# A change to a kernel

A Trainium2 kernel in raw Bass. Each change is traced through the code before it is run; then its result is given, and at the end why.

## The inputs

From the reference program:

~~~python
D_MODEL = 1024
BATCH = 1
SEQ = 256
DEPTH = 2
BLOCK = 128
MLA_HEADS = 8
MLA_NOPE = 64
MLA_ROPE = 32
MLA_V = 64
MLA_Q_RANK = 256
MLA_KV_RANK = 128
ROPE_BASE = 10000.0
CONV_CH = 256
CONV_GROUPS = 4
CONV_WIDTH = 31
SWA_HEADS = 4
SWA_KV_HEADS = 2
SWA_HEAD_DIM = 64
WINDOW = 128
MLA_OUT = MLA_HEADS * MLA_V
SWA_OUT = SWA_HEADS * SWA_HEAD_DIM
D_MIX = MLA_OUT + CONV_CH + SWA_OUT
IN_SPLITS = (MLA_Q_RANK, MLA_KV_RANK, MLA_ROPE, 2 * CONV_CH,
             SWA_HEADS * SWA_HEAD_DIM, SWA_KV_HEADS * SWA_HEAD_DIM, SWA_KV_HEADS * SWA_HEAD_DIM)
D_IN = 256 + 128 + 32 + 512 + 256 + 128 + 128
N_SUBKEYS = 128
N_EXPERTS = N_SUBKEYS * N_SUBKEYS
PEER_HEADS = 8
PEER_QDIM = 256
PEER_TOPK = 16
DN_ALPHA = (2 * DEPTH) ** 0.25
DN_BETA = (8 * DEPTH) ** -0.25
EPS = 1e-6
ADA_SCALE = 0.1
kernel_name = "hybrid_mla_conformer_swa_peer_deepnorm"
_drawn_inputs = setup_inputs
def setup_inputs(seed: int = 0) -> dict:
    key = jax.random.key(seed)
    ks = jax.random.split(key, 32)
    f32 = jnp.float32
    L, D = DEPTH, D_MODEL
    def nrm(k, shape, scale):
        return jax.random.normal(k, shape, f32) * scale
    def gain(k, shape):
        return 1.0 + 0.02 * jax.random.normal(k, shape, f32)
    return {
        "x": nrm(ks[0], (BATCH, SEQ, D), 1.0),
        "c": nrm(ks[1], (BATCH, D), 1.0),
        "w_ada": nrm(ks[2], (L, D, 6 * D), ADA_SCALE * D ** -0.5),
        "b_ada": nrm(ks[3], (L, 6 * D), 0.02),
        "w_in": nrm(ks[4], (L, D, D_IN), D ** -0.5),
        "g_q": gain(ks[5], (L, MLA_Q_RANK)),
        "w_uq": nrm(ks[6], (L, MLA_Q_RANK, MLA_HEADS * (MLA_NOPE + MLA_ROPE)), MLA_Q_RANK ** -0.5),
        "g_kv": gain(ks[7], (L, MLA_KV_RANK)),
        "w_ukv": nrm(ks[8], (L, MLA_KV_RANK, MLA_HEADS * (MLA_NOPE + MLA_V)), MLA_KV_RANK ** -0.5),
        "w_dw": nrm(ks[9], (L, CONV_WIDTH, CONV_CH), CONV_WIDTH ** -0.5),
        "b_dw": nrm(ks[10], (L, CONV_CH), 0.02),
        "g_conv": gain(ks[11], (L, CONV_CH)),
        "b_conv": nrm(ks[12], (L, CONV_CH), 0.02),
        "w_pw": nrm(ks[13], (L, CONV_CH, CONV_CH), CONV_CH ** -0.5),
        "b_pw": nrm(ks[14], (L, CONV_CH), 0.02),
        "sinks": nrm(ks[15], (L, SWA_HEADS), 1.0),
        "w_o": nrm(ks[16], (L, D_MIX, D), DN_BETA * D_MIX ** -0.5),
        "g_ln1": gain(ks[17], (L, D)),
        "b_ln1": nrm(ks[18], (L, D), 0.02),
        "w_pq": nrm(ks[19], (L, D, PEER_HEADS * PEER_QDIM), D ** -0.5),
        "sub_keys": nrm(ks[20], (L, PEER_HEADS, 2, N_SUBKEYS, PEER_QDIM // 2), (PEER_QDIM // 2) ** -0.5),
        "u_tab": nrm(ks[21], (L, N_EXPERTS, D), D ** -0.5),
        "v_tab": nrm(ks[22], (L, N_EXPERTS, D), DN_BETA),
        "g_ln2": gain(ks[23], (L, D)),
        "b_ln2": nrm(ks[24], (L, D), 0.02),
    }
def setup_inputs(seed=0):
    import zlib
    import numpy as np
    out = dict(_drawn_inputs(seed))
    spreads = {}
    factors = {'g_q': 4.278, 'g_kv': 3.329, 'g_conv': 2.699, 'b_conv': 3.123, 'sinks': 5.752}
    for name, (base, spread) in spreads.items():
        noise = np.random.default_rng([zlib.crc32(name.encode()), seed]).standard_normal(out[name].shape)
        drawn = base * np.exp(spread * noise) if base else spread * noise
        out[name] = __import__('jax').numpy.asarray(drawn.astype(out[name].dtype))
    for name, factor in factors.items():
        out[name] = (out[name] * factor).astype(out[name].dtype)
    return out
~~~

## The kernel

This version passes the check below. Parts that the changes do not touch are left out, as marked.

~~~python
import concourse.bass as bass
from concourse import mybir
from concourse.alu_op_type import AluOpType as ALU
from contextlib import ExitStack
F32 = mybir.dt.float32
U32 = mybir.dt.uint32
ACT = mybir.ActivationFunctionType
AX = mybir.AxisListType
P = 128
LAYERS = 2
D = 1024
SEQ = 256
TB = SEQ // P
KC = D // P
Q_RANK, KV_RANK, ROPE, CONV, TAPS = 256, 128, 32, 256, 31
MH, NOPE, MV = 8, 64, 64
QK = NOPE + ROPE
SH, SKV, SD = 4, 2, 64
AH = MH + SH
O_CQ, O_CKV, O_KR, O_CONV = 0, 256, 384, 416
O_QS, O_KS, O_VS = 928, 1184, 1312
D_IN = 1440
PROJ_N = D_IN // 3
CC = CONV // P
PAD = TAPS - 1
PH, PK, TOPK, NSUB = 8, 128, 16, 128
NEXP = NSUB * NSUB
GROUPS = PH * TB
ADA_N = 6 * D // GROUPS
# ... lines 30 to 44 left out
C_ONES = C_IOTA + NCAND
# ... lines 46 to 49 left out
SPAN = 4
# ... lines 51 to 56 left out
ADA_C = ADA_N // P
ADA_FIRST = 6
COLS_B = 6 * KC
GT1_ROW, SC2_ROW, SH2_ROW, GT2_ROW = range(4)
TICK = [None]
def hold(eng, sem, value):
    eng.wait_ge(sem, value)
    if not isinstance(value, int):
        eng.sem_inc(TICK[0], 1)
class Chain:
# ... lines 67 to 71 left out
    def sync(self):
        hold(self.eng, self.sem, self.base + self.n)
# ... lines 74 to 87 left out
def build(nc, x, c, w_ada, b_ada, w_in, g_q, w_uq, g_kv, w_ukv, w_dw, b_dw, g_conv, b_conv, w_pw,
          b_pw, sinks, w_o, g_ln1, b_ln1, w_pq, sub_keys, u_tab, v_tab, g_ln2, b_ln2, consts, out):
    ctx = ExitStack()
    with ctx:
        def sb(name, shape, dt=F32):
            return ctx.enter_context(nc.sbuf_tensor(name, shape, dt))
        cst = sb("cst", [P, C_END])
        win = sb("win", [P, KC * D_IN])
        ring = sb("ring", [P, UR + VR, D])
        wo = sb("wo", [P, KC * D])
        wpq = sb("wpq", [P, 2, KC * 2 * PK])
        mods = sb("mods", [P, 4, D])
# ... lines 100 to 106 stand in the diff
        skT = sb("skT", [P, 2 * PH, NSUB])
        ccol = sb("ccol", [P, KC])
# ... lines 109 to 111 left out
        wdT = sb("wdT", [P, CC, TAPS])
# ... lines 113 to 147 left out
        ones_col = cst[:, C_ONES:C_ONES + 1]
# ... lines 149 to 151 left out
        def view(t, lo, *shape):
            n = 1
            for d in shape:
                n *= d
            ap = t[:, lo:lo + n]
            if len(shape) == 2:
                return ap.rearrange("p (a b) -> p a b", a=shape[0])
            if len(shape) == 3:
                return ap.rearrange("p (a b c) -> p a b c", a=shape[0], b=shape[1])
            return ap
        def rows(ap, parts, shape):
            return ap[0:parts].rearrange("p (a b) -> p a b", a=shape)
        def over(ap, n):
            return ap.unsqueeze(1).to_broadcast([P, n, ap.shape[1]])
        def each(ap, n):
# ... lines 167 to 172 stand in the diff
        wuq = view(small, 0, 2, MH * QK)
        wukv = view(small, 1536, MH * (NOPE + MV))
        wpw = view(small, 2560, CC, CONV)
        rr = ring[:, :, :].rearrange("p s n -> p (s n)")
        proj = view(rr, 0, TB, D_IN)
        qrows = [view(rr, 2880 + t * MH * QK, MH, QK) for t in range(TB)]
        krows = [view(rr, 4416 + t * MH * QK, MH, QK) for t in range(TB)]
        vrows = [view(rr, 5952 + t * MH * MV, MH, MV) for t in range(TB)]
        pT = view(rr, 2880, AH, 2, P)
# ... lines 182 to 186 left out
        S = view(win, 5632, AH, 2 * P)
# ... lines 188 to 190 left out
        cqT = view(win, 10300, 2, SEQ)
        ckvT = view(win, 10812, SEQ)
        wdraw = view(win, 11068, CONV)
        orow, oT = h, hT
        hnT = cacc
        sk_raw = view(win, 0, 2 * PH, PK)
        eq = view(junk, 0, TOPK // 2, NCAND)
        pb = [ctx.enter_context(nc.psum_tensor(f"pb{i}", [P, 512], F32)) for i in range(8)]
        Y = [(pb[0], pb[1]), (pb[2], pb[3])]
# ... lines 200 to 217 stand in the diff
        conv_col_made conv_act conv_pw_made conv_pw_out sc_made mask_out max_ready exp_out pT_made
        pT_out o_made o_out oT_made oT_out mix_made ln1_done h2_ready h2T_made h2T_out sk_made sk_out
# ... lines 220 to 223 left out
        TICK[0] = s["tick"]
        first_in = [ctx.enter_context(nc.semaphore(f"first_in{i}")) for i in range(ADA_FIRST)]
# ... lines 226 to 229 left out
        v_flat = v_tab.rearrange("l e d -> (l e) d")
        @block.sync
# ... lines 232 to 241 stand in the diff
                sp.dma_start(wukv, w_ukv[l]).then_inc(got, 16)
                sp.dma_start(wpw, w_pw[l].rearrange("(k p) n -> p k n", p=P)).then_inc(got, 16)
                sp.dma_start(cols[:, 0:2], g_q[l].rearrange("(k p) -> p k", p=P), allow_slow_non_contiguous=True).then_inc(got, 16)
                sp.dma_start(cols[:, 2:3], g_kv[l].rearrange("(k p) -> p k", p=P), allow_slow_non_contiguous=True).then_inc(got, 16)
                for j, w in enumerate((b_dw, g_conv, b_conv, b_pw)):
                    sp.dma_start(cols[:, 3 + 2 * j:5 + 2 * j], w[l].rearrange("(k p) -> p k", p=P),
                                 allow_slow_non_contiguous=True).then_inc(got, 16)
                sp.dma_start(sinkb[:, :], sinks[l:l + 1, :].to_broadcast([P, SH])).then_inc(got, 16)
            def wpq_load(l, hd):
                src = w_pq[l].rearrange("(k p) n -> p k n", p=P)[:, :, hd * 2 * PK:(hd + 1) * 2 * PK]
                sp.dma_start(wpq_w[hd % 2], src).then_inc(s[f"wpq_in{hd % 2}"], 16)
            def ln_load(l, gain, offset):
                for j, w in enumerate((gain, offset)):
                    sp.dma_start(lnr[:, j, :], w[l:l + 1, :].to_broadcast([P, D])).then_inc(s["ln_in"], 16)
            sp.dma_start(raw_b, b_ada.rearrange("l (j p) -> (l j) p", p=P)).then_inc(s["rows_in"], 16)
            for j, w in enumerate((g_ln1, b_ln1, g_ln2, b_ln2)):
                n = LAYERS * KC
                sp.dma_start(raw_ln[j * n:(j + 1) * n, :], w.rearrange("l (k p) -> (l k) p", p=P)
                             ).then_inc(s["rows_in"], 16)
            def chunk_load(i):
# ... lines 262 to 267 stand in the diff
            sp.wait_ge(s["terms_ready"], 3)
            sp.dma_start(win_w, w_in[0].rearrange("(k p) n -> p k n", p=P)).then_inc(s["win_in"], 16)
# ... lines 270 to 321 stand in the diff
                sp.wait_ge(s["ln2_done"], TB * (LAYERS - 1) + t + 1)
                sp.dma_start(out[0, t * P:(t + 1) * P, :], xs[:, t, :]).then_inc(s["out_stored"], 16)
            sp.wait_ge(s["out_stored"], 16 * TB)
        @block.gpsimd
        def _(pool):
            asked = gained = 0
            def reciprocal_roots(lo, n, times):
                nonlocal asked
                for _ in range(times):
                    asked += 1
# ... lines 332 to 337 stand in the diff
                gained += 1
# ... lines 339 to 345 stand in the diff
                for t in range(TB):
                    pool.wait_ge(s["h2_ready"], TB * l + t + 1)
                    pool.wait_ge(s["h2T_made"], 4 * l + 2 * (t + 1))
                    gain_and_offset(t, s["ln1_done"])
                def gather_u(i, t, k):
                    hold(pool, s["u_used"], i * TOPK + (U_TURN * l + k + 1))
                    nc.gpsimd.indirect_dma_start(
                        out=ring[:, k % UR, :], out_offset=None, in_=u_flat,
                        in_offset=bass.IndirectOffsetOnAxis(ap=uidx[:, t, k:k + 1], axis=0)
# ... lines 355 to 370 left out
                pool.wait_ge(s["idx_ready"], GROUPS * l + 1)
# ... lines 372 to 374 left out
                reciprocal_roots(13, 1, TB)
                if l + 1 < LAYERS:
# ... lines 377 to 379 left out
                        gain_and_offset(t, s["ln2_done"])
        @block.scalar
# ... lines 382 to 401 stand in the diff
            nb, nl = LAYERS * COLS_B, 4 * LAYERS * KC
            copy(colT[:, 0:nb], pb[0][:, 0:nb])
            copy(colT[:, nb:nb + nl], pb[1][:, 0:nl]).then_inc(s["cols_out"], 1)
            sums_out(0)
            for l in range(LAYERS):
                act.wait_ge(s["cols_ready"], 1 if l == 0 else l + 2)
# ... lines 408 to 424 left out
                for t in range(TB):
                    cut = slice(t * P, (t + 1) * P)
                    act.wait_ge(s["sw_made"], 4 * l + 2 * t + 1)
                    copy(qsT[0:SD, :, cut], rows(pb[4 + 2 * t], SD, 4)).then_inc(s["sw_out"], 1)
                    act.wait_ge(s["sw_made"], 4 * l + 2 * t + 2)
                    copy(ksT[0:SD, :, cut], rows(pb[5 + 2 * t][:, 0:2 * P], SD, 2)).then_inc(s["sw_out"], 1)
                for t in range(TB):
                    cut = slice(t * P, (t + 1) * P)
# ... lines 433 to 438 left out
                copy(hc[:, :, PAD:PAD + SEQ], rows(pb[0], P, 2)).then_inc(s["conv_in_out"], 1)
                act.wait_ge(s["wd_made"], l + 1)
                copy(wdT[:, :, :], rows(pb[1][:, 0:2 * P], P, 2)[:, :, 0:TAPS]).then_inc(s["wd_out"], 1)
                for t in range(TB):
                    bank = pb[4:8] if t == 0 else pb[0:4]
# ... lines 444 to 447 left out
                    for n in range(2):
                        act.wait_ge(s["qkv_made"], 8 * l + 4 * t + n + 3)
                        kv = rows(bank[2 + n], P, 4)
                        copy(krows[t][:, 4 * n:4 * n + 4, 0:NOPE], kv[:, :, 0:NOPE]).then_inc(s["qkv_out"], 1)
                        copy(vrows[t][:, 4 * n:4 * n + 4, :], kv[:, :, NOPE:NOPE + MV]).then_inc(s["qkv_out"], 1)
                if l == 0:
                    sums_out(2)
                for t in range(TB):
                    bank = pb[4:8] if t == 0 else pb[0:4]
                    for n in range(4):
                        act.wait_ge(s["hq_made"], 8 * l + 4 * t + n + 1)
                        to = (qTh, kTh)[n // 2]
                        copy(to[0:QK, 4 * (n % 2):4 * (n % 2) + 4, t * P:(t + 1) * P], rows(bank[n], QK, 4)
                             ).then_inc(s["hq_out"], 1)
                for t in range(TB):
# ... lines 463 to 468 stand in the diff
                        e = f(S[:, a, lo:2 * P], S[:, a, lo:2 * P], ACT.Exp, bias=nmax[:, a:a + 1],
                              scale=MLA_SCALE if a < MH else SWA_SCALE, accum_out=rsum[:, a:a + 1])
                    e.then_inc(s["exp_out"], 1)
                    for n in range(3 if t == 0 else 6):
                        act.wait_ge(s["pT_made"], 9 * l + 3 * t + n + 1)
                        if t == 0:
                            copy(pT[:, 4 * n:4 * n + 4, 1, :], rows(pb[n], P, 4)).then_inc(s["pT_out"], 1)
# ... lines 476 to 479 left out
                for b in range(4):
                    act.wait_ge(s["oT_made"], 4 * l + b + 1)
                    t, n = b // 2, b % 2
                    cut = slice(t * P, (t + 1) * P)
# ... lines 484 to 496 left out
                e.then_inc(s["conv_pw_out"], 1)
# ... lines 498 to 503 stand in the diff
                def query_out(g):
                    hold(act, s["q_made"], g + (GROUPS * l + 1))
                    copy(qrow[:, :], Q_BANK[:, 0:2 * PK]).then_inc(s["q_out"], 1)
                    hold(act, s["qT_made"], g + (GROUPS * l + 1))
                    copy(qT2[:, :, :], rows(QS_BANK[:, 0:2 * P], P, 2)).then_inc(s["qT_out"], 1)
                def scores_out(g, t):
                    hold(act, s["s_made"], g + (GROUPS * l + 1))
                    copy(sc[:, t, :, :], rows(QS_BANK[:, 2 * P:4 * P], P, 2)).then_inc(s["s_out"], 1)
# ... lines 512 to 524 left out
                def body(it, i, j, last):
                    t = j % TB
                    hold(act, s["coef_ready"], i + (GROUPS * l + 1))
                    asks = not (last and j + 3 >= SPAN)
# ... lines 529 to 532 left out
                    if asks:
                        hold(act, s["idx_ready"], i + (GROUPS * l + 2))
                        scores_out(i + 3, (j + 3) % TB)
                    diagonals(i, t, (13,))
# ... lines 537 to 544 stand in the diff
                    t = g % TB
                    if g < TB:
                        for half in range(2):
                            act.wait_ge(s["h2T_made"], 4 * l + 2 * t + half + 1)
                            for k in range(4):
                                kk = 4 * half + k
                                e = f(hT[:, kk, t * P:(t + 1) * P], pb[2 * t + half][:, k * P:(k + 1) * P],
# ... lines 552 to 554 left out
                    if g == 2:
                        act.wait_ge(s["idx_ready"], GROUPS * l + 1)
                    scores_out(g, t)
                rows_out(l, GT2_ROW, ADA_BANK)
# ... lines 559 to 564 stand in the diff
            v = nc.vector
            chain = Chain(dve, s["dve_chain"])
            roots = [0]
            def layer_norm(t, src_bank, gate, done):
                xt, ht = xs[:, t, :], h[:, t, :]
                for n in range(2):
                    cut = slice(n * 512, (n + 1) * 512)
                    chain(v.scalar_tensor_tensor(ht[:, cut], gate[:, cut], 1.0, src_bank[n][:, :],
# ... lines 573 to 583 left out
            def gain_and_offset(to, t, gain, offset, done):
                chain(v.tensor_tensor(to[:, t, :], xs[:, t, :], gain, ALU.mult))
                chain.sync()
                v.tensor_tensor(to[:, t, :], to[:, t, :], offset, ALU.add).then_inc(done, 1)
# ... lines 588 to 591 left out
            def ln_cols(which, l):
                lo = LAYERS * COLS_B + (which * LAYERS + l) * KC
# ... lines 594 to 602 left out
            def norm_stats(src, n):
# ... lines 604 to 609 left out
                v.tensor_scalar(stat[:, 13:14], stat[:, 13:14], EPS, None, ALU.add).then_inc(s["var_ready"], 1)
                roots[0] += 1
                dve.wait_ge(s["root_out"], roots[0])
            def terms(i):
                if i < ADA_FIRST:
                    dve.wait_ge(first_in[i], 16)
                else:
                    dve.wait_ge(s[f"ada_in{i % 2}"], 16 * ((i - ADA_FIRST) // 2 + 1))
                if i >= 4:
                    dve.wait_ge(s["ada_made"], i - 3)
                w, place = ada_tile(i), terms_place(i)
                for k in range(KC):
                    if k == 0:
                        e = v.tensor_scalar(place, w[:, k, :], ccol[:, k:k + 1], None, ALU.mult)
                    else:
                        chain.sync()
                        e = v.scalar_tensor_tensor(place, w[:, k, :], ccol[:, k:k + 1], place, ALU.mult, ALU.add)
                    if k < KC - 1:
                        chain(e)
                    else:
                        e.then_inc(s["terms_ready"], 1)
            dve.wait_ge(s["consts_in"], 16)
            dve.wait_ge(s["cs_ready"], 1)
            for i in range(ADA_FIRST):
                terms(i)
# ... lines 635 to 641 stand in the diff
                    dve.wait_ge(s["cols_ready"], 1)
                for t in range(TB):
                    dve.wait_ge(s["hT_made"], 4 * l + 2 * t + 2)
                    for k in range(4, KC):
                        e = v.tensor_scalar(hT[:, k, t * P:(t + 1) * P], pb[2 * t + 1][:, (k - 4) * P:(k - 3) * P],
                                            mcol(l, SC1, k), mcol(l, SH1, k), ALU.mult, ALU.add)
# ... lines 648 to 682 left out
                a_ = proj[:, :, O_CONV:O_CONV + CONV]
# ... lines 684 to 688 left out
                half = ROPE // 2
                for t in range(TB):
# ... lines 691 to 711 left out
                    v.tensor_tensor(q2, tmp[2], tmp[3], ALU.add).then_inc(s["rope_ready"], 1)
                    dve.wait_ge(s["rope_ready"], TB * l + t + 1)
                def taps(k0, k1):
                    for k in range(k0, k1):
                        for n in range(CC):
                            src = hc[:, n, k:k + SEQ]
                            if k == 0:
                                chain(v.tensor_scalar(cacc[:, n, :], src, wdT[:, n, 0:1], cols[:, 3 + n:4 + n],
                                                      ALU.mult, ALU.add))
                            else:
                                chain(v.scalar_tensor_tensor(cacc[:, n, :], src, wdT[:, n, k:k + 1],
                                                             cacc[:, n, :], ALU.mult, ALU.add))
                        chain.sync()
# ... lines 725 to 731 stand in the diff
                    for n in range(3 if t == 0 else 6):
                        dve.wait_ge(s["sc_made"], 9 * l + 3 * t + n + 1)
                        if t == 0:
                            e = v.tensor_tensor(S[:, 4 * n:4 * n + 4, P:2 * P], rows(pb[n], P, 4),
                                                over(own_mask, 4), ALU.add)
# ... lines 737 to 744 left out
                    chain(v.tensor_scalar(nmax[:, 0:MH], rowmax[:, 0:MH], -MLA_SCALE, None, ALU.mult))
                    chain(v.scalar_tensor_tensor(rowmax[:, MH:AH], rowmax[:, MH:AH], SWA_SCALE, sinkb[:, :],
                                                 ALU.mult, ALU.max))
                    chain.sync()
# ... lines 749 to 757 stand in the diff
                    chain(v.reciprocal(rinv[:, t, :], rsum[:, :]))
                    chain.sync()
                    dve.wait_ge(s["o_made"], TB * l + t + 1)
                    chain(v.tensor_tensor(rows(orow[:, t, 0:512], P, MH), rows(pb[0], P, MH),
                                          each(rinv[:, t, 0:MH], MV), ALU.mult))
                    v.tensor_tensor(rows(orow[:, t, 512:768], P, SH), rows(pb[1][:, 0:256], P, SH),
# ... lines 764 to 770 stand in the diff
                dve.wait_ge(s["conv_row_made"], l + 1)
                for t in range(TB):
                    norm_stats(pb[7][:, t * CONV:(t + 1) * CONV], CONV)
                    chain(v.tensor_scalar(crow[:, t, :], pb[7][:, t * CONV:(t + 1) * CONV], stat[:, 12:13],
                                          stat[:, 13:14], ALU.subtract, ALU.mult))
                    chain.sync()
                dve.sem_inc(s["conv_norm"], 1)
# ... lines 778 to 780 left out
                for t in range(TB):
                    dve.wait_ge(s["mix_made"], TB * l + t + 1)
                    bank = pb[2 * t:2 * t + 2]
                    dve.wait_ge(s["rep_out"], 4 * l + GT1_ROW + 1)
                    layer_norm(t, bank, mods[:, GT1_ROW, :], s["hn_ready"])
                    dve.wait_ge(s["hn_ready"], TB * l + t + 1)
                    dve.wait_ge(s["rep_out"], 4 * l + SH2_ROW + 1)
                    gain_and_offset(h, t, mods[:, SC2_ROW, :], mods[:, SH2_ROW, :], s["h2_ready"])
                def picks(g, t, part):
# ... lines 790 to 825 left out
                    elif part < 7:
                        lo = (part - 5) * (TOPK // 2)
                        cut = slice(lo, lo + TOPK // 2)
# ... lines 829 to 835 left out
                def pairs(to, of):
                    lo = 0
# ... lines 838 to 841 left out
                def product(g, t, k):
                    uses = TOPK // UR
                    hold(dve, u_in[k % UR], (g * uses) * 16 + 16 * (GROUPS * uses * l + k // UR + 1))
                    v.scalar_tensor_tensor(ring[:, k % UR, :], ring[:, k % UR, :], 1.0, h[:, t, :], ALU.mult,
                                           ALU.mult, accum_out=dots[:, t, k:k + 1]).then_inc(s["u_used"], 1)
                def coefficients(g, t):
# ... lines 848 to 851 left out
                    v.scalar_tensor_tensor(coef[:, t, :], gel[:, t, :], ginv[:, t:t + 1], gexp[:, t, :],
                                           ALU.mult, ALU.mult).then_inc(s["coef_ready"], 1)
# ... lines 854 to 868 left out
                dve.sem_inc(s["u_used"], UR)
                dve.wait_ge(s["idx_ready"], GROUPS * l + 1)
# ... lines 871 to 876 left out
                retrieval_loop(dve, body, chain, DVE_STEPS)
# ... lines 878 to 884 stand in the diff
                    dve.sem_inc(s["cols_ready"], 1)
                else:
                    dve.wait_ge(s["ln_in"], 64 * (l + 1))
                for t in range(TB):
                    dve.wait_ge(s["y_made"], TB * l + t + 1)
                    if l + 1 < LAYERS:
                        layer_norm(t, Y[t], mods[:, GT2_ROW, :], s["xn_ready"])
                        dve.wait_ge(s["xn_ready"], TB * l + t + 1)
                    else:
                        layer_norm(t, Y[t], mods[:, GT2_ROW, :], None)
                        gain_and_offset(xs, t, lnr[:, 0, :], lnr[:, 1, :], s["ln2_done"])
        @block.tensor
# ... lines 897 to 912 stand in the diff
                    pe.wait_ge(s["terms_ready"], i + 1)
                    for m in range(ADA_C):
                        col = (i - batch[0]) * ADA_C + m
                        e = mm(bank[:, col:col + 1], terms_place(i)[:, m * P:(m + 1) * P], ones_col, start=True, stop=True)
                    e.then_inc(s["ada_made"], 1)
            def spread(l, part, of, banks):
                for k in range(KC):
                    e = mm(banks[k // 4][:, (k % 4) * P:(k % 4 + 1) * P], mcol(l, of, k).to_broadcast([P, P]), ident,
                           start=True, stop=True)
                e.then_inc(s["rep_made"], 1)
            pe.wait_ge(s["consts_in"], 16)
            pe.wait_ge(s["rows_in"], 16 * 5)
            tr(pb[0][:, 0:LAYERS * COLS_B], raw_b, ident[0:LAYERS * COLS_B, 0:LAYERS * COLS_B])
            n = 4 * LAYERS * KC
            tr(pb[1][:, 0:n], raw_ln, ident[0:n, 0:n]).then_inc(s["cols_made"], 1)
            sums(range(ADA_FIRST))
            pe.wait_ge(s["cols_out"], 1)
            for l in range(LAYERS):
                for b in range(4):
                    t, half = b // 2, b % 2
                    if l == 0:
                        pe.wait_ge(s["x_in"], 16)
                    else:
                        pe.wait_ge(s["xn_ready"], TB * (l - 1) + t + 1)
                    for k in range(4):
                        kk = 4 * half + k
# ... lines 939 to 945 stand in the diff
                    pe.wait_ge(s["hTd_out"], TB * l + (t + 1 if b < 4 else TB))
                    to = pb[(4 + b) % 8 if b < 4 else b - 4][:, 0:PROJ_N]
                    for k in range(KC):
                        e = mm(to, hT[:, k, t * P:(t + 1) * P], win_w[:, k, n * PROJ_N:(n + 1) * PROJ_N],
                               start=k == 0, stop=k == KC - 1)
# ... lines 951 to 964 left out
                    e.then_inc(s["sw_made"], 1)
# ... lines 966 to 972 stand in the diff
                pe.wait_ge(s["glu_ready"], l + 1)
# ... lines 974 to 984 left out
                for t in range(TB):
                    bank = pb[4:8] if t == 0 else pb[0:4]
                    cut = slice(t * P, (t + 1) * P)
# ... lines 988 to 995 left out
                    for n in range(2):
                        mm(bank[2 + n][:, :], ckvT[:, cut], wukv[:, n * 512:(n + 1) * 512], start=True, stop=True
                           ).then_inc(s["qkv_made"], 1)
                if l == 0:
                    pe.wait_ge(s["qkv_out"], 6)
                    sums(sums_behind_qkv)
                for t in range(TB):
                    bank = pb[4:8] if t == 0 else pb[0:4]
                    pe.wait_ge(s["qkv_out"], 12 * l + 6 * (t + 1))
# ... lines 1005 to 1011 stand in the diff
                        e.then_inc(s["hq_made"], 1)
                def scores(t, a, to):
# ... lines 1014 to 1016 left out
                    return mm(to, q_[:, t * P:(t + 1) * P], k_[:, 0:n], start=True, stop=True)
# ... lines 1018 to 1032 left out
                def outputs(t):
                    for a in range(AH):
                        to = pb[0][:, a * MV:(a + 1) * MV] if a < MH else pb[1][:, (a - MH) * SD:(a - MH + 1) * SD]
# ... lines 1036 to 1043 left out
                for n in range(4, 6):
                    to = pb[7] if n == 4 else pb[2]
                    for a in range(2):
                        e = scores(1, 2 * n + a, to[:, a * 2 * P:(a + 1) * 2 * P])
                    e.then_inc(s["sc_made"], 1)
# ... lines 1049 to 1055 stand in the diff
                    for a in range(2):
                        for kb in range(2):
                            e = tr(to[:, (2 * a + kb) * P:(2 * a + kb + 1) * P], S[:, 2 * n + a, kb * P:(kb + 1) * P], ident)
# ... lines 1059 to 1067 left out
                for t in range(TB):
                    for n in range(6):
                        to = pb[3 + 2 * t] if n < 4 else pb[4 + 2 * t]
# ... lines 1071 to 1079 left out
                pe.wait_ge(s["wo_in"], 16 * (l + 1))
# ... lines 1081 to 1095 left out
                pe.wait_ge(s["cols_ready"], l + 2)
                spread(l, GT1_ROW, GT1, pb[5:7])
                pe.wait_ge(s["conv_pw_out"], l + 1)
                for n in range(2):
                    e = output_product(0, n, of_conv, last=True)
                e.then_inc(s["mix_made"], 1)
                output_product(1, 0, range(KC), first=True, last=True)
                spread(l, SC2_ROW, SC2, (pb[4], pb[7]))
# ... lines 1104 to 1109 stand in the diff
                    for k in range(4):
                        e = tr(pb[4 + b][:, k * P:(k + 1) * P], sk_raw[:, 4 * b + k, :], ident)
                    e.then_inc(s["sk_made"], 1)
                pe.wait_ge(s["sk_out"], 4 * (l + 1))
                def query_products(g, t, slot, turn, ks):
                    if ks[0] == 0:
                        hold(pe, s[f"wpq_in{slot}"], turn)
# ... lines 1117 to 1142 left out
                def body(it, i, j, last):
                    t = j % TB
                    asks = not (last and j + 3 >= SPAN)
                    hd = (j + 3) // TB
                    for k in range(TOPK):
                        if asks and 4 <= k < 8:
                            query_products(i + 3, (j + 3) % TB, hd % 2,
                                           it * 16 + 16 * (PH // 2 * l + (j + 3) // SPAN + 1),
                                           range(2 * k - 8, 2 * k - 6))
                        weigh(i, t, k)
                        if asks and k == 8:
# ... lines 1154 to 1163 stand in the diff
                        e.then_inc(s["y_made"], 1)
                for g in range(3):
                    t = g % TB
                    if g < TB:
                        pe.wait_ge(s["hn_ready"], TB * l + t + 1)
                        for half in range(2):
                            for k in range(4):
                                kk = 4 * half + k
                                e = tr(pb[2 * t + half][:, k * P:(k + 1) * P], xs[:, t, kk * P:(kk + 1) * P], ident)
                            e.then_inc(s["h2T_made"], 1)
                        pe.wait_ge(s["h2T_out"], 4 * l + 2 * (t + 1))
                    query_products(g, t, (g // TB) % 2, 16 * (PH // 2 * l + 1), range(KC))
                    query_transposes(g)
                    query_scores(g, g // TB)
                for t in range(TB):
                    for n in range(2):
# ... lines 1180 to 1185 stand in the diff
    k = np.zeros((P, C_END), np.float32)
    i, j = np.arange(P)[:, None], np.arange(P)[None, :]
# ... lines 1188 to 1192 left out
    half = ROPE // 2
# ... lines 1194 to 1222 left out
~~~

## The check

Each version is built for the chip and then run in the instruction-level simulator with its race detector on. The run must end, and the outputs must be finite and agree with the reference within bounds. A version can fail by a data race, a semaphore race, a deadlock, NaN or inf, wrong values, a read of memory that it has not written, or a refusal by the build. The simulator fills memory that was never written with NaN and refuses most reads of bytes that still belong to an earlier tile.

## Change 1, to the kernel above

~~~diff
--- before.py
+++ after.py
@@ -100,7 +100,7 @@
         modc = sb("modc", [P, LAYERS, COLS_B])
         colT = sb("colT", [P, LAYERS * (COLS_B + 4 * KC)])
         lift = sb("lift", [P, KC])
-        lnr = sb("lnr", [P, 2, D])
+        lnr3 = sb("lnr3", [P, 3, D])
         xs = sb("xs", [P, TB, D])
         h = sb("h", [P, TB, D])
         hT = sb("hT", [P, KC, SEQ])
@@ -167,6 +167,7 @@
             return ap.unsqueeze(2).to_broadcast([P, ap.shape[1], n])
         win_w = view(win, 0, KC, D_IN)
         wo_w = view(wo, 0, KC, D)
+        lnr = lnr3[:, 0:2, :]
         ada_w = [view(wo, t * KC * ADA_N, KC, ADA_N) for t in range(2)]
         wpq_w = [wpq[:, t, :].rearrange("p (k n) -> p k n", k=KC) for t in range(2)]
         small = wpq[:, :, :].rearrange("p s n -> p (s n)")
@@ -200,18 +201,25 @@
         Q_BANK, QS_BANK, ADA_BANK = pb[4], pb[5], (pb[6], pb[7])
         def mcol(l, part, k):
             return modc[:, l, part * KC + k:part * KC + k + 1]
-        def ada_bank(j):
-            return ADA_BANK[j % 2][:, 0:ADA_C]
         sum_batches = [(range(ADA_FIRST), pb[6]), (range(6, 13), pb[2]), (range(13, 15), pb[7]), (range(15, 16), pb[0])]
         sums_behind_projection = {1: (6,), 2: (7, 8), 3: (9,), 4: (10,), 5: (11, 12)}
         sums_behind_qkv, sums_behind_scores = (13, 14), (15,)
+        POOL_CHUNKS, POOL_BATCH = 10, 7
+        IN_SPAN = POOL_CHUNKS + 2
         def ada_tile(i):
             lo = KC * ADA_N
             return (view(win, 0, KC, ADA_N), view(win, lo, KC, ADA_N), view(win, 2 * lo, KC, ADA_N),
                     view(rr, 0, KC, ADA_N), view(rr, lo, KC, ADA_N))[i] if i < 5 else ada_w[i % 2]
+        def pool_tile(i):
+            tiles = (view(lnr3[:, :, :].rearrange("p a n -> p (a n)"), 0, KC, ADA_N), ada_w[0], ada_w[1])
+            return tiles[(i - 1) % 3 if i else 0]
+        def pool_place(i):
+            if i < POOL_BATCH:
+                return mods[:, :, :].rearrange("p a n -> p (a n)")[:, i * ADA_N:(i + 1) * ADA_N]
+            return view(rr, 6976 + (i - POOL_BATCH) * ADA_N, ADA_N)
         def terms_place(i):
             return h[:, i % 2, (i // 2 % 2) * 512:(i // 2 % 2) * 512 + ADA_N]
-        names = """tick dve_chain consts_in c_in x_in cs_ready rows_in cols_made cols_out cols_ready ada_in0 ada_in1 ada_made terms_ready
+        names = """tick dve_chain consts_in c_in x_in cs_ready rows_in cols_made cols_out cols_ready ada_in0 ada_in1 ada_made terms_ready pool_terms pool_chain pool_in0 pool_in1 pool_in2 pool_made pool_out late_in0 late_in1 late_made late_out
         ada_out xn_ready hTd_out hn_ready rep_made rep_out win_in small_in wo_in ln_in skr_in wdr_in hT_made hT_out proj_made
         proj_out sw_made sw_out rms_ready glu_sig glu_ready cn_made cn_out qkv_made qkv_out rope_ready
         hq_made hq_out conv_in_made conv_in_out wd_made wd_out conv_ready conv_row_made conv_norm
@@ -232,10 +240,6 @@
         def _(sp):
             sp.dma_start(cst[:, :], consts).then_inc(s["consts_in"], 16)
             sp.dma_start(ccol[:, :], c.rearrange("b (k p) -> p (b k)", p=P), allow_slow_non_contiguous=True).then_inc(s["c_in"], 16)
-            def ada_load(l, i, slot):
-                cut = bass.ds(i * ADA_N, ADA_N)
-                sp.dma_start(ada_w[slot], w_ada[l].rearrange("(k p) n -> p k n", p=P)[:, :, cut]
-                             ).then_inc(s[f"ada_in{slot}"], 16)
             def load_small(l):
                 got = s["small_in"]
                 sp.dma_start(wuq, w_uq[l].rearrange("(k p) n -> p k n", p=P)).then_inc(got, 16)
@@ -262,6 +266,11 @@
                 got = first_in[i] if i < ADA_FIRST else s[f"ada_in{i % 2}"]
                 sp.dma_start(ada_tile(i), w_ada[0].rearrange("(k p) n -> p k n", p=P)[:, :, i * ADA_N:(i + 1) * ADA_N]
                              ).then_inc(got, 16)
+            def next_load(i, to, got):
+                sp.dma_start(to, w_ada[1].rearrange("(k p) n -> p k n", p=P)[:, :, i * ADA_N:(i + 1) * ADA_N]
+                             ).then_inc(got, 16)
+            def pool_load(i):
+                next_load(i, pool_tile(i), s[f"pool_in{i % 3}"])
             for i in range(ADA_FIRST):
                 chunk_load(i)
             sp.dma_start(xs[:, :, :], x[0].rearrange("(t p) d -> p t d", p=P)).then_inc(s["x_in"], 16)
@@ -270,52 +279,55 @@
             for i in (ADA_FIRST, ADA_FIRST + 1):
                 sp.wait_ge(s["terms_ready"], ADA_FIRST)
                 chunk_load(i)
+            pool_load(0)
             for l in range(LAYERS):
                 if l:
                     sp.wait_ge(s["s_made"], GROUPS * l)
                 load_small(l)
                 if l:
-                    sp.wait_ge(s["ada_made"], GROUPS * (l + 1))
+                    sp.wait_ge(s["late_made"], GROUPS - POOL_CHUNKS)
                     sp.dma_start(wo_w, w_o[l].rearrange("(k p) n -> p k n", p=P)).then_inc(s["wo_in"], 16)
                 else:
-                    for i in range(ADA_FIRST + 2, GROUPS - 2):
+                    for i in range(ADA_FIRST + 2, GROUPS):
                         sp.wait_ge(s["terms_ready"], i - 1)
                         chunk_load(i)
+                        if i == 11:
+                            sp.wait_ge(s["pool_terms"], 1)
+                            pool_load(1)
                 sp.wait_ge(s["proj_made"], 3 * TB * (l + 1))
                 sp.dma_start(wdraw[0:TAPS, :], w_dw[l]).then_inc(s["wdr_in"], 16)
                 if l == 0:
-                    for i in range(GROUPS - 2, GROUPS):
-                        sp.wait_ge(s["terms_ready"], i - 1)
-                        chunk_load(i)
+                    for i in range(2, POOL_CHUNKS):
+                        if i < 4:
+                            sp.wait_ge(s["terms_ready"], GROUPS - 3 + i)
+                        else:
+                            sp.wait_ge(s["pool_terms"], i - 2)
+                        pool_load(i)
+                    sp.wait_ge(s["pool_terms"], POOL_CHUNKS)
                 else:
                     sp.wait_ge(s["ln2_done"], TB * l)
+                if l == 0:
+                    sp.dma_start(wo_w, w_o[l].rearrange("(k p) n -> p k n", p=P)).then_inc(s["wo_in"], 16)
                 ln_load(l, g_ln1, b_ln1)
                 sp.wait_ge(s["sc_made"], 9 * (l + 1))
                 sp.dma_start(sk_raw, sub_keys[l].rearrange("h q n d -> n (h q) d")).then_inc(s["skr_in"], 16)
-                if l == 0:
-                    sp.wait_ge(s["terms_ready"], GROUPS)
-                    sp.dma_start(wo_w, w_o[l].rearrange("(k p) n -> p k n", p=P)).then_inc(s["wo_in"], 16)
                 sp.wait_ge(s["mix_made"], TB * (l + 1))
                 for hd in range(2):
                     wpq_load(l, hd)
                 ahead = l + 1 < LAYERS
                 if ahead:
-                    for j in range(2):
-                        ada_load(l + 1, j, j)
+                    for i in range(POOL_CHUNKS, IN_SPAN):
+                        next_load(i, ada_w[i % 2], s[f"late_in{i % 2}"])
                 for hd in range(2, PH):
                     sp.wait_ge(s["q_made"], GROUPS * l + TB * (hd - 1))
                     wpq_load(l, hd)
                     if hd == 2:
                         sp.wait_ge(s["ln1_done"], TB * (l + 1))
                         ln_load(l, g_ln2, b_ln2)
-                    if ahead:
-                        for i in (2 * hd - 2, 2 * hd - 1):
-                            sp.wait_ge(s["ada_made"], GROUPS * (l + 1) + i - 1)
-                            ada_load(l + 1, i, i % 2)
                 if ahead:
-                    for i in (GROUPS - 2, GROUPS - 1):
-                        sp.wait_ge(s["ada_made"], GROUPS * (l + 1) + i - 1)
-                        ada_load(l + 1, i, i % 2)
+                    for i in range(IN_SPAN, GROUPS):
+                        sp.wait_ge(s["late_made"], i - POOL_CHUNKS - 1)
+                        next_load(i, ada_w[i % 2], s[f"late_in{i % 2}"])
                     sp.wait_ge(s["sk_made"], 4 * (l + 1))
                     sp.dma_start(win_w, w_in[l + 1].rearrange("(k p) n -> p k n", p=P)).then_inc(s["win_in"], 16)
             for t in range(TB):
@@ -332,6 +344,20 @@
                     pool.wait_ge(s["var_ready"], asked)
                     nc.gpsimd.tensor_tensor(stat[:, lo:lo + n], stat[:, lo:lo + n],
                                             cst[:, C_HALF:C_HALF + n], ALU.pow).then_inc(s["root_out"], 1)
+            chained = 0
+            def terms(i):
+                nonlocal chained
+                pool.wait_ge(s[f"pool_in{i % 3}"], 16 * (i // 3 + 1))
+                w = pool_tile(i)
+                half, quarter = KC // 2, KC // 4
+                c_each = ccol[:, :].unsqueeze(2).to_broadcast([P, KC, ADA_N])
+                for to, a_, b_, op in ((w, w, c_each, ALU.mult),
+                                       (w[:, 0:half], w[:, 0:half], w[:, half:KC], ALU.add),
+                                       (w[:, 0:quarter], w[:, 0:quarter], w[:, quarter:half], ALU.add)):
+                    nc.gpsimd.tensor_tensor(to, a_, b_, op).then_inc(s["pool_chain"], 1)
+                    chained += 1
+                    pool.wait_ge(s["pool_chain"], chained)
+                nc.gpsimd.tensor_tensor(pool_place(i), w[:, 0, :], w[:, 1, :], ALU.add).then_inc(s["pool_terms"], 1)
             def gain_and_offset(t, done):
                 nonlocal gained
                 nc.gpsimd.tensor_tensor(xs[:, t, :], xs[:, t, :], lnr[:, 0, :], ALU.mult).then_inc(s["gained"], 1)
@@ -339,7 +365,14 @@
                 pool.wait_ge(s["gained"], gained)
                 nc.gpsimd.tensor_tensor(xs[:, t, :], xs[:, t, :], lnr[:, 1, :], ALU.add).then_inc(done, 1)
             for l in range(LAYERS):
-                reciprocal_roots(0, 2, TB)
+                reciprocal_roots(0, 2, 1)
+                if l == 0:
+                    pool.wait_ge(s["cs_ready"], 1)
+                    terms(0)
+                reciprocal_roots(0, 2, 1)
+                if l == 0:
+                    for i in range(1, POOL_CHUNKS):
+                        terms(i)
                 reciprocal_roots(13, 1, TB)
                 reciprocal_roots(13, 1, TB)
                 pool.wait_ge(s["ln_in"], 64 * l + 32)
@@ -382,20 +415,23 @@
         def _(act):
             copy = nc.scalar.copy
             f = nc.scalar.activation
-            def ada_out(l, i, bank):
-                hold(act, s["ada_made"], i + (GROUPS * l + 1))
-                copy(modc[:, l, bass.ds(i * ADA_C, ADA_C)], bank).then_inc(s["ada_out"], 1)
             def sums_out(n):
                 chunks, bank = sum_batches[n]
                 act.wait_ge(s["ada_made"], chunks[-1] + 1)
                 lo, m = chunks[0] * ADA_C, len(chunks) * ADA_C
                 copy(modc[:, 0, lo:lo + m], bank[:, 0:m]).then_inc(s["ada_out"], len(chunks))
+            def pool_sums_out(n, bank):
+                lo, hi = ((0, POOL_BATCH), (POOL_BATCH, POOL_CHUNKS))[n]
+                act.wait_ge(s["pool_made"], n + 1)
+                copy(modc[:, 1, lo * ADA_C:hi * ADA_C], bank[:, 0:(hi - lo) * ADA_C]).then_inc(s["pool_out"], 1)
+            def late_out(i):
+                act.wait_ge(s["late_made"], i - POOL_CHUNKS + 1)
+                copy(modc[:, 1, i * ADA_C:(i + 1) * ADA_C], ADA_BANK[i % 2][:, 0:ADA_C]).then_inc(s["late_out"], 1)
             def rows_out(l, part, banks):
                 act.wait_ge(s["rep_made"], 4 * l + part + 1)
                 for n in range(2):
                     e = copy(mods[:, part, n * 512:(n + 1) * 512], banks[n][:, :])
                 e.then_inc(s["rep_out"], 1)
-            act.sem_inc(s["ada_out"], 2)
             act.wait_ge(s["c_in"], 16)
             f(ccol[:, :], ccol[:, :], ACT.Silu).then_inc(s["cs_ready"], 1)
             act.wait_ge(s["cols_made"], 1)
@@ -463,6 +499,7 @@
                     lo = P if t == 0 else 0
                     if l == 0 and t == 1:
                         sums_out(3)
+                        pool_sums_out(0, pb[1])
                     act.wait_ge(s["max_ready"], TB * l + t + 1)
                     f(sinkd[:, :], sinkd[:, :], ACT.Exp)
                     for a in range(AH):
@@ -498,6 +535,8 @@
                 rows_out(l, GT1_ROW, pb[5:7])
                 rows_out(l, SC2_ROW, (pb[4], pb[7]))
                 rows_out(l, SH2_ROW, pb[5:7])
+                if l == 0:
+                    pool_sums_out(1, pb[1])
                 for b in range(4):
                     act.wait_ge(s["sk_made"], 4 * l + b + 1)
                     copy(skT[:, 4 * b:4 * b + 4, :], rows(pb[4 + b], P, 4)).then_inc(s["sk_out"], 1)
@@ -537,8 +576,8 @@
                     if not (last and j + 2 >= SPAN):
                         gate_exp(i + 2, t)
                     diagonals(i, t, (14, 15))
-                    if l + 1 < LAYERS:
-                        ada_out(l + 1, i, ada_bank(j))
+                    if last and l == 0:
+                        late_out(IN_SPAN + j)
                     if not (last and j + 1 >= SPAN):
                         gelu(i + 1, (j + 1) % TB)
                 for g in range(3):
@@ -559,6 +598,9 @@
                 gate_exp(0, 0)
                 gate_exp(1, 1)
                 gelu(0, 0)
+                if l == 0:
+                    for i in range(POOL_CHUNKS, IN_SPAN):
+                        late_out(i)
                 retrieval_loop(act, body)
         @block.vector
         def _(dve):
@@ -635,7 +677,7 @@
             dve.wait_ge(s["cols_out"], 1)
             for l in range(LAYERS):
                 if l == 0:
-                    dve.wait_ge(s["ada_out"], 2 + ADA_FIRST)
+                    dve.wait_ge(s["ada_out"], ADA_FIRST)
                     add_offsets(0, 0, ADA_FIRST * ADA_C)
                     first = modc[:, 0, SC1 * KC:(SC1 + 1) * KC]
                     v.tensor_scalar(first, first, 1.0, None, ALU.add).then_inc(s["cols_ready"], 1)
@@ -725,7 +767,9 @@
                 dve.wait_ge(s["conv_in_out"], l + 1)
                 dve.wait_ge(s["wd_out"], l + 1)
                 dve.wait_ge(s["small_in"], 16 * SMALL_LOADS * (l + 1))
-                taps(0, 16)
+                if l == 0:
+                    terms(15)
+                taps(0, 6)
                 for t in range(TB):
                     if t:
                         dve.wait_ge(s["pT_made"], 9 * l + 3)
@@ -749,9 +793,7 @@
                     chain(v.tensor_scalar(nmax[:, MH:AH], rowmax[:, MH:AH], -1.0, None, ALU.mult))
                     v.tensor_tensor(sinkd[:, :], sinkb[:, :], rowmax[:, MH:AH], ALU.subtract
                                     ).then_inc(s["max_ready"], 1)
-                    taps(16 if t == 0 else 24, 24 if t == 0 else TAPS)
-                    if l == 0 and t == 0:
-                        terms(15)
+                    taps(6 if t == 0 else 19, 19 if t == 0 else TAPS)
                     dve.wait_ge(s["exp_out"], TB * l + t + 1)
                     chain(v.tensor_tensor(rsum[:, MH:AH], rsum[:, MH:AH], sinkd[:, :], ALU.add))
                     chain.sync()
@@ -764,7 +806,7 @@
                                     each(rinv[:, t, MH:AH], SD), ALU.mult).then_inc(s["o_out"], 1)
                 chain.sync()
                 if l == 0:
-                    dve.wait_ge(s["ada_out"], 2 + GROUPS)
+                    dve.wait_ge(s["ada_out"], GROUPS)
                     add_offsets(0, ADA_FIRST * ADA_C, COLS_B)
                     fold(0, SC2, SH2, ln_cols(0, 0), ln_cols(1, 0))
                     dve.sem_inc(s["cols_ready"], 1)
@@ -878,7 +920,8 @@
                 dve.wait_ge(s["ln1_done"], TB * (l + 1))
                 dve.wait_ge(s["rep_out"], 4 * l + GT2_ROW + 1)
                 if l + 1 < LAYERS:
-                    dve.wait_ge(s["ada_out"], 2 + GROUPS * (l + 2))
+                    dve.wait_ge(s["pool_out"], 2)
+                    dve.wait_ge(s["late_out"], GROUPS - POOL_CHUNKS)
                     add_offsets(l + 1, 0, COLS_B)
                     fold(l + 1, SC1, SH1, ln_cols(2, l), ln_cols(3, l))
                     fold(l + 1, SC2, SH2, ln_cols(0, l + 1), ln_cols(1, l + 1))
@@ -897,16 +940,22 @@
         def _(pe):
             mm = nc.tensor.matmul
             tr = nc.tensor.transpose
-            def ada(l, i, j, turn, to, ms):
-                if ms[0] == 0:
-                    hold(pe, s[f"ada_in{j % 2}"], turn)
-                    hold(pe, s["ada_out"], i + (GROUPS * l + 1))
-                for m in ms:
+            def late(i):
+                pe.wait_ge(s[f"late_in{i % 2}"], 16 * ((i - POOL_CHUNKS) // 2 + 1))
+                if i >= IN_SPAN:
+                    pe.wait_ge(s["late_out"], i - POOL_CHUNKS - 1)
+                for m in range(ADA_C):
                     for k in range(KC):
-                        e = mm(to[:, m:m + 1], ada_w[j % 2][:, k, m * P:(m + 1) * P], ccol[:, k:k + 1],
+                        e = mm(ADA_BANK[i % 2][:, m:m + 1], ada_w[i % 2][:, k, m * P:(m + 1) * P], ccol[:, k:k + 1],
                                start=k == 0, stop=k == KC - 1)
-                if ms[-1] == ADA_C - 1:
-                    e.then_inc(s["ada_made"], 1)
+                e.then_inc(s["late_made"], 1)
+            def pool_sums(chunks, bank):
+                pe.wait_ge(s["pool_terms"], chunks[-1] + 1)
+                for q in chunks:
+                    for m in range(ADA_C):
+                        col = (q - chunks[0]) * ADA_C + m
+                        e = mm(bank[:, col:col + 1], pool_place(q)[:, m * P:(m + 1) * P], ones_col, start=True, stop=True)
+                e.then_inc(s["pool_made"], 1)
             def sums(chunks):
                 for i in chunks:
                     batch, bank = next(b for b in sum_batches if i in b[0])
@@ -939,7 +988,8 @@
                         e = tr(pb[b][:, k * P:(k + 1) * P], xs[:, t, kk * P:(kk + 1) * P], ident)
                     e.then_inc(s["hT_made"], 1)
                 pe.wait_ge(s["win_in"], 16 * (l + 1))
-                pe.wait_ge(s["ada_out"], 2 + (GROUPS * (l + 1) if l else ADA_FIRST))
+                if l == 0:
+                    pe.wait_ge(s["ada_out"], ADA_FIRST)
                 for b in range(6):
                     t, n = b // 3, b % 3
                     pe.wait_ge(s["hT_out"], TB * l + (t + 1 if b < 4 else TB))
@@ -966,7 +1016,7 @@
                 for t in range(TB):
                     pe.wait_ge(s["rms_ready"], TB * l + t + 1)
                     if l == 0 and t == 0:
-                        pe.wait_ge(s["ada_out"], 3 + sum_batches[1][0][-1])
+                        pe.wait_ge(s["ada_out"], 1 + sum_batches[1][0][-1])
                     for n in range(3):
                         e = tr(pb[2 + t][:, n * P:(n + 1) * P], proj[:, t, n * P:(n + 1) * P], ident)
                     e.then_inc(s["cn_made"], 1)
@@ -1005,7 +1055,7 @@
                     pe.wait_ge(s["rope_ready"], TB * l + t + 1)
                     for n in range(4):
                         if l == 0 and t == 0 and n == 3:
-                            pe.wait_ge(s["ada_out"], 3 + sums_behind_qkv[-1])
+                            pe.wait_ge(s["ada_out"], 1 + sums_behind_qkv[-1])
                         src = (qrows, krows)[n // 2][t]
                         for a in range(4):
                             e = tr(bank[n][0:QK, a * P:(a + 1) * P], src[:, 4 * (n % 2) + a, :], ident)
@@ -1049,7 +1099,8 @@
                 if l == 0:
                     pe.wait_ge(s["o_out"], 1)
                     sums(sums_behind_scores)
-                    pe.wait_ge(s["ada_out"], 2 + GROUPS)
+                    pool_sums(range(POOL_BATCH), pb[1])
+                    pe.wait_ge(s["pool_out"], 1)
                 pe.wait_ge(s["exp_out"], TB * (l + 1))
                 for n in range(6):
                     to = pb[3 + n] if n < 5 else pb[2]
@@ -1104,6 +1155,9 @@
                 pe.wait_ge(s["rep_out"], 4 * l + GT1_ROW + 1)
                 spread(l, SH2_ROW, SH2, pb[5:7])
                 output_product(1, 1, range(KC), first=True, last=True).then_inc(s["mix_made"], 1)
+                if l == 0:
+                    pe.wait_ge(s["hn_ready"], 1)
+                    pool_sums(range(POOL_BATCH, POOL_CHUNKS), pb[1])
                 pe.wait_ge(s["skr_in"], 16 * (l + 1))
                 pe.wait_ge(s["rep_out"], 4 * l + SH2_ROW + 1)
                 for b in range(4):
@@ -1154,10 +1208,8 @@
                             query_transposes(i + 3)
                         if asks and k == 9:
                             query_scores(i + 3, it * (SPAN // TB) + hd)
-                        if l + 1 < LAYERS and k in (10, 11, 12):
-                            ada(l + 1, i, j, it * (SPAN // 2 * 16) +
-                                16 * (GROUPS // 2 * (l + 1) - ADA_FIRST // 2 + j // 2 + 1),
-                                ada_bank(j), range(k - 10, k - 9))
+                        if last and l == 0 and k == 11:
+                            late(IN_SPAN + j)
                     if last and j >= SPAN - TB:
                         for n in range(2):
                             e = mm(Y[t][n][:, :], zero_row, any_row, start=False, stop=True)
@@ -1180,6 +1232,9 @@
                         e = mm(Y[t][n][:, :], zero_row, any_row, start=True, stop=False)
                 spread(l, GT2_ROW, GT2, ADA_BANK)
                 pe.wait_ge(s["rep_out"], 4 * l + GT2_ROW + 1)
+                if l == 0:
+                    for i in range(POOL_CHUNKS, IN_SPAN):
+                        late(i)
                 pe.sem_inc(s["v_used"], VR)
                 retrieval_loop(pe, body)
 def shape_constants(np):
~~~

### Trace

1. The diff, hunk by hunk.
 - `lnr` becomes `lnr3 [P,3,D]`, and `lnr` is a view of its first two rows.
 - `ada_bank` goes. `pool_tile`, `pool_place` (in `mods` and `rr`) and the `pool_*`/`late_*` semaphores arrive.
 - SP: layer 1's chunks 0..9 load for Pool and 10..15 "late". All layer 0 chunks load before the `proj_made` wait, and the `wo` load moves.
 - Pool: `terms(0)` stands between two root calls, `terms(1..9)` after them.
 - ACT: `pool_sums_out` from `pb[1]`, `late_out` from `ADA_BANK`; the seed of 2 on `ada_out` is gone.
 - DVE: `terms(15)` comes earlier, taps are split 6/19/31, waits are renumbered.
 - PE: `late`, `pool_sums` into `pb[1]`, renumbered waits.

2. Shapes. `ADA_N` = 6144/16 = 384, `ADA_C` = 3, and a tile is 8*384 = 3072 words, exactly `lnr3`. Places 0..6 in `mods` end at word 2688 of 4096. Places 7..9 in `rr` span 6976..8128. The last printed tenant, `vrows[1]`, ends at 5952+2*512 = 6976, and `pT` ends at 2880+3072 = 5952. No printed view overlaps. Views in lines 182 to 186 and the ring depth are left out. Growth is 4 KiB per partition; `C_END` and several tensors are left out, so no total can be formed.

3. Pool's tiles. `(i - 1) % 3 if i else 0` gives lnr3 for 0, 1, 4, 7; `ada_w[0]` for 2, 5, 8; `ada_w[1]` for 3, 6, 9. Load 1 waits `pool_terms` 1, so tile 0 is consumed. Load 2 waits `terms_ready` 15 (chunk 14 left `ada_w[0]`) and load 3 waits 16 (chunk 15 left `ada_w[1]`). Load 4 waits `pool_terms` 2 and load 9 waits 7 (`terms(6)` done). `wo` and `ln_load` follow `pool_terms` 10. Every overwrite is ordered.

4. Can two loads share one semaphore in flight? `pool_in0` serves 0, 3, 6, 9: load 3 follows `pool_terms` 1 and load 6 follows 4. `pool_in1`: load 4 follows 2. `pool_in2`: load 5 follows 3. Each previous load has been waited for by its consumer. The Trainium skill's DMA page warns about exactly that sharing; here it does not occur.

5. Pool arithmetic. Eight planes are multiplied by a broadcast `ccol`, halved to four, to two, then added to one. Each full or halving step raises `pool_chain`, and `pool.wait_ge(s["pool_chain"], chained)` precedes the next. All operands are SBUF fp32 on all partitions, with no PSUM access. `ccol` is Silu'd before `cs_ready` 1, which Pool waits for.

6. Does SP now cycle with DVE? After `chunk_load(11)` SP waits `pool_terms` 1. That needs the first root, hence DVE's first `var_ready`. Chunk 12 is loaded only afterwards. If DVE ran `terms(12)` before its first norm, this would hang. The placement of `terms(6)` to `terms(14)` is in lines 648 to 711, left out. PE's printed waits do not force it: projections for t=0 are b=0..2, and sums 11 and 12 stand behind b=5. A DVE order with terms 6..11 at most before the first norm is live. The printed lines show no cycle, but this stays open.

7. SP's `chunk_load(15)` now waits `terms_ready` 14 before `wdraw` is loaded. DVE's `terms(13)` must then not stand behind something needing `wd_out`. The printed `wd_out` wait comes after the left-out lines; whether `terms(13)` follows a q/kv wait there is not printed. `terms(15)`, now before `taps(0, 6)`, waits chunk 15, whose load needs only `terms_ready` 14, and `ada_made` 12. It feeds `terms_ready` 16 for Pool's load 3. That part is live.

8. `terms_place(15)` is `h[:, 1, 512:896]`, and `orow = h`. DVE's first output row writes `h[:,0,0:768]`, which is disjoint. The second waits `o_made` 2, which follows PE's `sums((15,))` in program order. Its predecessor there, chunk 11, is covered by `ada_made` 12. Closed.

9. First `pool_sums` into `pb[1]`. PE waits `o_out` 1, so DVE has read t=0's outputs from `pb[0]` and `pb[1]`. It waits `pool_terms` 7, then `pool_out` 1 before going on to `outputs(1)`. ACT runs `sums_out(3)` and then `pool_sums_out(0, pb[1])`; the Trainium skill calls ACT strict FIFO, so `pool_out` 1 also covers the `pb[0]` read whose `ada_out` wait was removed. ACT stops there before `max_ready` 2, but PE needs only `o_out` 1, which t=0's exp already fed. No cycle. `mods` is rewritten by `rows_out(GT1)` only after a later PE `rep_made`.

10. Second `pool_sums` into `pb[1]`. PE waits `hn_ready` 1, raised after the t=0 layer norm consumed `pb[0:2]`. Question: the h2 transposes of t=0 write `pb[1]` again with no `pool_out` 2 wait. They follow `pe.wait_ge(s["sk_out"], 4 * (l + 1))`, and ACT's sk copies stand after `pool_sums_out(1, pb[1])`. Closed. Gathers into `rr`'s places wait `idx_ready` 1, which needs query scores issued after these matmuls.

11. Late chunks. Loads 10 and 11 follow `mix_made` 2, so `wo` is free. PE's `late(10)` and `late(11)` follow the GT2 `rep_out` wait, so `pb[6]` and `pb[7]` are evacuated. `late(12)` waits `late_in0` 32 and `late_out` 1; `late(14)` waits 48 and 3; `late(15)` waits `late_in1` 48 and 4. Loads 12..15 wait `late_made` 1..4, each freeing the slot named. In the last span j=0..3 gives 12..15 on both PE and ACT. `late_made` and `late_out` reach 6 = `GROUPS - POOL_CHUNKS`. The `wo` load of layer 1 waits the same 6.

12. Renumbering. With the seed of 2 gone, `2 + ADA_FIRST` becomes `ADA_FIRST`, `3 + ...` becomes `1 + ...`, and `2 + GROUPS` becomes `GROUPS`. All agree. Layer 1's modulation is guarded by `pool_out` 2 and `late_out` 6 before `add_offsets(l + 1, 0, COLS_B)`. PE's removed layer 1 `ada_out` wait guarded no remaining access: its banks were read before DVE's `xn_ready`.

13. Pool order for the roots: one, `terms(0)`, one, `terms(1..9)`, then the 13-column roots. DVE's t=1 norm waits only for `terms(0)`, whose load was issued before the layer loop. The conv roots wait for `terms(9)`, which depends on SP loads and `terms_ready` 16, raised before the conv norm. Live. Taps 0..6, 6..19 and 19..31 cover each tap once.

14. No fault is established by the printed lines. The riskiest new access is `pb[1]` rewritten by the h2 transposes, closed by the `sk_out` wait. The residual risk is a hang at SP's `pool_terms` 1 wait before chunk 12, or at `terms_ready` 14 before `wdraw`, both depending on unprinted DVE order. The forecast is a pass.

Verdict before the run: it passes the check (chance of passing: 69 in 100).

### Result

The version passed the check.

## Why change 1 passed

A near version failed with a data race:

~~~text
RaceCondition: Single-core race (core 0)
WRITE(wo) without proper synchronization with prior op WRITE(wo) that updates late_in1 to 48, but this WRITE only waited on late_in1 >= 32. Both are SDMA packets (numbered per (queue, engine) ring, over the whole run, in the order their producers registered them): prior is packets on HWDGE queue of SP (qSPDynamicHW) engines 0,1,2,3,4,5,6,7,8,9,10,11,12,13,14,15 (#65 on engine 0); current is packets on HWDGE queue of SP (qSPDynamicHW) engines 0,1,2,3,4,5,6,7,8,9,10,11,12,13,14,15 (#77 on engine 0): same ring (engine 0), but no packet from #65 up to (not including) #77 carries DMB or WB, and a b [cut]
[cut]
~~~

From that version to this one:

~~~diff
--- before.py
+++ after.py
@@ -286,4 +286,5 @@
                 load_small(l)
                 if l:
+                    sp.wait_ge(s["late_made"], GROUPS - POOL_CHUNKS)
                     sp.dma_start(wo_w, w_o[l].rearrange("(k p) n -> p k n", p=P)).then_inc(s["wo_in"], 16)
                 else:
~~~

The tightest place is the reuse of `wo` at the start of layer 1. The late chunks 10 to 15 land in `ada_w[i % 2]`, which are views of `wo`, and `wo_w` covers the whole of it. SP issues chunk 15 into `ada_w[1]` after `late_made` 4. PE's `late(13)` raises that count, having waited for `late_in1` 32.

The last guard before that load in the near version, `sp.wait_ge(s["s_made"], GROUPS * l)`, needs 16 query-score groups. The sixteenth is issued at j = 0 of the last span, at k == 9, before `late(12)` at k == 11. It therefore says nothing about chunks 12 to 15; SP's own `late_made` 4 covers 12 and 13, and nothing covers 14 and 15.

The near version lacks `sp.wait_ge(s["late_made"], GROUPS - POOL_CHUNKS)`. Its message names exactly this pair: a write of `wo` that updates `late_in1` to 48, then another write of `wo` that has waited only for 32. The DMA page's rule is that the same engine or queue does not order two DMAs, and only the full completion count does.

In this version SP waits for `late_made` 6. PE raises that after `late(15)`, which waits for `late_in1` 48 and then reads the tile. Chunk 14 is covered by `late(14)` at `late_in0` 48. Both the landing and the last reads precede the `w_o` load.

On a chip. No chip run of this version is shown, and a pass in the simulator leaves that open.

The trace in hindsight. The forecast was right. Step 11 decided it: it counts `late_in1` to 48 for `late(15)`, `late_made` to 6, and ends "The `wo` load of layer 1 waits the same 6", which is the line the near version lacks. Step 14 named `pb[1]` as the riskiest access instead; its closure by `sk_out` in step 10 holds. Steps 6 and 7 rested on left-out DVE order for chunks 6 to 14, and step 2 on unprinted views and the ring depth. The result settles in the simulator that neither SP wait hangs, that the build has room, and that no reported overlap arises.

To carry over. When weight chunks are staged in a buffer that a later DMA refills, check that the refill waits for the last consumer of the last chunk: a count that admitted that chunk's own load proves only an earlier one landed.
